# A change to a kernel

A Trainium2 kernel in raw Bass. Each change is traced through the code before it is run; then its result is given, and at the end why.

## The inputs

From the reference program:

~~~python
D_MODEL = 1024
BATCH = 1
SEQ = 256
DEPTH = 1
GRID_W = 64
CTX_LEN = 256
D_MIX = D_MODEL
CONV_CH = D_MIX // 2
CONV_WIDTH = 31
N_HEADS = 8
HEAD_DIM = (D_MIX - CONV_CH) // N_HEADS
ATTN_W = N_HEADS * HEAD_DIM
NA_ROWS = 8
NA_COLS = 16
QB_W = 16
KB_W = 32
N_EXPERTS = 16
D_EXPERT = 2048
EC_FACTOR = 2
N_MOD = 6
EPS = 1e-6
NEG_INF = -1e30
W_IN_COLS = 2 * CONV_CH + 3 * ATTN_W
DEPTH_2 = 2
CHUNK = 64
Q_BLOCK = 128
N_A_LAYERS = DEPTH_2 // 2
N_B_LAYERS = DEPTH_2 - N_A_LAYERS
NEG = -1e30
A_HEADS = 16
A_HEAD_DIM = D_MODEL // A_HEADS
IDX_HEADS = 8
IDX_DIM = 64
TOPK_MAX = 256
A_IN_COLS = A_HEADS * A_HEAD_DIM + 2 * A_HEAD_DIM + IDX_HEADS * IDX_DIM + IDX_DIM + IDX_HEADS
N_BUCKETS = 32
MAX_DISTANCE = 128
B_HEADS = 16
QK_NOPE = 64
QK_ROPE = 32
QK_DIM = QK_NOPE + QK_ROPE
V_DIM = 64
KV_LORA = 256
Q_LORA = 384
ROPE_THETA = 10000.0
D_FF = 4 * D_MODEL
_drawn_inputs = setup_inputs
def setup_inputs(seed=0):
    out = dict(first_inputs(seed))
    for name, value in second_inputs(seed + 1).items():
        if name != "x":
            out[name + "_2"] = value
    return out
def setup_inputs(seed=0):
    import zlib
    import numpy as np
    out = dict(_drawn_inputs(seed))
    spreads = {}
    factors = {'norm_mix_g': 3.491,
     'conv_b': 2.843,
     'conv_ln_g': 3.9,
     'conv_ln_b': 3.824,
     'rpb': 5.154,
     'norm_ffn_g': 2.805,
     'a_q_norm_2': 8.0,
     'a_k_norm_2': 8.0,
     'kv_norm_2': 8.0,
     'kv_lora_norm_2': 8.0,
     'k_norm_2': 8.0,
     'b_attn_norm_2': 8.0,
     'b_q_lora_norm_2': 8.0,
     'b_q_norm_2': 8.0}
    for name, (base, spread) in spreads.items():
        noise = np.random.default_rng([zlib.crc32(name.encode()), seed]).standard_normal(out[name].shape)
        drawn = base * np.exp(spread * noise) if base else spread * noise
        out[name] = jnp.asarray(drawn.astype(out[name].dtype))
    for name, factor in factors.items():
        out[name] = (out[name] * factor).astype(out[name].dtype)
    return out
~~~

## The kernel

This version passes the check below. Parts that the changes do not touch are left out, as marked.

~~~python
from contextlib import ExitStack
import numpy as np
import concourse.bass as bass
from concourse import mybir
F32 = mybir.dt.float32
F32R = mybir.dt.float32r
ALU = mybir.AluOpType
ACT = mybir.ActivationFunctionType
AX = mybir.AxisListType.X
P = 128
T = 256
NT = T // P
D = 1024
KD = D // P
# ... lines 15 to 17 left out
GRID_W = 64
# ... lines 19 to 22 left out
NA_ROWS, NA_COLS = 8, 16
HD = 64
RPB_R, RPB_C = 2 * NA_ROWS - 1, 2 * NA_COLS - 1
L_CTX = 256
N_EXP = 16
# ... lines 28 to 35 left out
N_BUCKETS = 32
REL = 2 * T - 1
QK_NOPE, QK_ROPE, QK_DIM = 64, 32, 96
# ... lines 39 to 41 left out
SLOT = 4096
# ... lines 43 to 48 left out
V_C, V_CC, V_MIX, V_FFN, V_A, V_KV, V_B, V_MLP = 0, 8, 16, 24, 32, 40, 48, 56
V_CB, V_LG, V_LB, V_KVL, V_QL, V_AQ, V_AK, V_KN, V_QN, V_END = 72, 76, 80, 84, 86, 89, 90, 91, 92, 93
# ... lines 51 to 72 left out
def bucket_rows():
    half, exact = N_BUCKETS // 2, N_BUCKETS // 4
# ... lines 75 to 80 left out
class Banks:
    def __init__(self, full, free, chunk_used):
        self.full, self.free, self.chunk_used = full, free, chunk_used
        self.fills, self.signals, self.at, self.last, self.marks = [0] * 8, [0] * 8, {}, 7, {}
    def add(self, name, chunk=None, among=range(8)):
# ... lines 86 to 88 left out
        self.last = b
# ... lines 90 to 96 left out
    def filled(self, name):
        b, _, n, chunk = self.at[name]
        return (self.full[b], n) if chunk is None else (self.chunk_used, chunk + 1)
# ... lines 100 to 107 left out
    def wait_all_free(self, eng, mark, among=range(8)):
        for b, n in enumerate(self.marks[mark]):
            if n and b in among:
# ... lines 111 to 113 left out
        self.eng, self.sem, self.n, self.turn = eng, sem, 0, 0
# ... lines 115 to 122 left out
def two_blocks(nc, I, out, rel_scratch):
    ctx = ExitStack()
    with ctx:
# ... lines 126 to 128 left out
        def sem(name):
            if name not in sems:
                sems[name] = ctx.enter_context(nc.semaphore(name))
            return sems[name]
        REGIONS = {"ring": [SLOTS, SLOT], "xn": [NT, D], "feat": [4096], "big": [6144], "mid": [4096], "low": [4096],
# ... lines 134 to 138 left out
        x = sb("x", [P, NT, D])
        brow = sb("brow", [P, 3, 512])
        vT = sb("vT", [P, V_END])
# ... lines 142 to 144 left out
        A1 = sb("A1", [P, 2, KD])
        A2 = sb("A2", [P, KD])
        B2 = sb("B2", [P, KD])
        wr = sb("wr", [P, KD, N_EXP])
        kn_bc = sb("kn_bc", [P, QK_ROPE])
        qn_bc = sb("qn_bc", [P, QK_ROPE])
# ... lines 151 to 167 left out
        ctxt = cut(low, 0, NT, D)
# ... lines 169 to 171 left out
        g1bc, g2y = cut(low, 0, D), low[:, 1024:1536]
# ... lines 173 to 188 left out
        G, Gw, gfin = cut(big, 0, NT, 512), cut(big, 1024, NT, 512), cut(big, 2048, D)
# ... lines 190 to 207 left out
        ckr, dq = cut(xnf, 0, NT, KV_LORA + QK_ROPE), cut(xnf, 576, NT, Q_LORA)
# ... lines 209 to 211 left out
        q_squares, k_squares = cut(browf, 0, NT, HEADS // 2, QK_DIM), cut(prob, 0, NT * HEADS, QK_NOPE)
# ... lines 213 to 218 left out
        w_mod, w_in, w_out = I["w_mod"][0], I["w_in"][0], I["w_out"][0]
        chunks = []
        def chunk(src):
            chunks.append(src)
            return len(chunks) - 1
        def mod_chunk(r, kp):
            return chunk(w_mod[2 * P * kp:2 * P * (kp + 1), 2048 * r:2048 * (r + 1)].rearrange("(k p) n -> p k n", p=P))
        mods = {(0, kp): mod_chunk(0, kp) for kp in range(4)}
# ... lines 227 to 234 stand in the diff
        chunks += [None] * (PER_EXP * N_EXP)
        FIRST_SPLIT = len(chunks)
        A_CUTS = [(1024, 1536), (1536, A_COLS), (0, 512), (512, 1024)]
        pa_c = [chunk(cols(I["a_w_in_2"][0], a, b)) for a, b in A_CUTS]
        wo2 = [chunk(cols(I["a_w_o_2"][0], 512 * n, 512 * (n + 1))) for n in range(2)]
        first_mlp = [len(chunks)]
        chunks += [None] * (2 * N_FC)
        dkv_c, dq_c = chunk(cols(I["w_dkv_2"], 0, KV_LORA + QK_ROPE)), chunk(cols(I["b_w_dq_2"][0], 0, Q_LORA))
        ukv_c = chunk(cols(I["w_ukv_2"], 0, HEADS * 2 * HD))
        uq_c = [chunk(cols(I["b_w_uq_2"][0], 768 * n, 768 * (n + 1))) for n in range(2)]
        wo3 = [chunk(cols(I["b_w_o_2"][0], 512 * n, 512 * (n + 1))) for n in range(2)]
# ... lines 246 to 249 left out
        def mlp_src(layer, c, down):
            if down:
                return I["mlp_w_down_2"][layer, bass.ds(c * FC, FC), :].rearrange("(k p) n -> p k n", p=P)
            return I["mlp_w_up_2"][layer, :, bass.ds(c * FC, FC)].rearrange("(k p) n -> p k n", p=P)
        early_split = list(proj.values())
# ... lines 255 to 261 left out
        def high_slot(n):
            return EARLY + early_split.index(n) % 2 if n < FIRST_EXP else (slot(n) + RAW) % SLOTS
        def loads(n):
            return slot_full[slot(n)], 16 * sum(1 for m in range(n + 1) if slot(m) == slot(n))
        def last_user(n, s):
            return max([m + 1 for m in range(n) if slot(m) == s or m in early_split and high_slot(m) == s], default=0)
        def split_no(n):
            return early_split.index(n) if n < FIRST_EXP else len(early_split) + n - FIRST_SPLIT
        def held(n, k):
            return ring[:, slot(n), :].rearrange("p (k n) -> p k n", k=k)
        def held_as(n, src):
            k, w = src.shape[1], src.shape[2]
            return ring[:, slot(n), 0:k * w].rearrange("p (k n) -> p k n", k=k)
        def loaded(n, width):
            return ring[:, slot(n), 0:width]
        def high(n, width):
            return ring_r[:, high_slot(n), 0:width]
        def low_part(n, width):
            return ring_r[:, slot(n), 0:width]
        def split_as(n, k, width):
            return tuple(v(n, k * width).rearrange("p (k n) -> p k n", k=k) for v in (high, low_part))
        def width_of(n):
            return SLOT if chunks[n] is None else chunks[n].shape[1] * chunks[n].shape[2]
        slot_full = [sem(f"slot_full{s}") for s in range(SLOTS)]
        chunk_used = sem("chunk_used")
        banks = Banks([sem(f"bank_full{b}") for b in range(8)], [sem(f"bank_free{b}") for b in range(8)], chunk_used)
        def group(*names, chunk=None, among=range(8)):
            for i, name in enumerate(names):
                banks.add(name, chunk if i == len(names) - 1 else None, among)
# ... lines 291 to 307 stand in the diff
        N_AT = 16
        MODS_AT = (2, 5, 8, 11)
        def attention_groups(pre, n, among=range(8)):
            group(f"{pre}S0", f"{pre}S1", among=among)
            for i in range(n + 1):
                if i + 2 < n:
                    group(f"{pre}S{i + 2}", among=among)
                if i < n:
                    group(f"{pre}T{i}", among=among)
                if i:
                    group(f"{pre}O{i - 1}", among=among)
        group("mod2", among=[7], chunk=mods[2, 3])
        attention_groups("na", N_AT, unmodded)
        group("modT2", "bc2", "bc3")
        def out_groups(name, cs):
            for n in range(2):
                group(f"{name}0{n}")
            for n in range(2):
                group(f"{name}1{n}", chunk=cs[n])
        out_groups("wo", wo1)
        banks.mark("sums")
        group(*(f"x2T{i}" for i in range(4)), "lg", "affT", "mkT", "pos", among=range(4))
        banks.mark("experts")
        group(*(f"hT{i}" for i in range(4)), among=range(6))
        for i in range(2):
            group(f"pa{i}0", f"pa{i}1", chunk=pa_c[i])
        group("qiT0", "qiT1", "wi", "kkT", "ix0", "ix1", "ix2", "ix3", "ix4", "ix5")
        for i in range(2, 4):
            group(f"pa{i}0", f"pa{i}1", chunk=pa_c[i])
        group(*(f"q2T{i}" for i in range(4)))
        attention_groups("sa", N_AT)
        out_groups("ao", wo2)
        group(*(f"m0T{i}" for i in range(4)))
        banks.mark("mlp0")
        group(*(f"bT{i}" for i in range(4)), among=range(6))
        group("ckr0", "ckr1", chunk=dkv_c)
        group("dq0", "dq1", chunk=dq_c)
        group("ckvT")
        group(*(f"ukv{t}{n}" for t in range(NT) for n in range(4)), chunk=ukv_c)
        group("dqT0", "dqT1")
        for n in range(2):
            group(*(f"uq{t}{2 * n + m}" for t in range(NT) for m in range(2)), chunk=uq_c[n])
        group(*(f"k3T{i}" for i in range(8)), *(f"q3T{i}" for i in range(8)))
        attention_groups("la", N_AT)
        out_groups("bo", wo3)
        group(*(f"m1T{i}" for i in range(4)))
# ... lines 354 to 359 left out
        def sparse_heads(i):
            first = 4 * (i % 8 // 2) + i % 2
            return slice(first, first + 3, 2)
        in_parts = [f"{g}{i}" for g, n in (("hT", 4), ("m0T", 4), ("bT", 4), ("bTq", 4)) for i in range(n)]
        in_parts += ["ckvT", "dqT0", "dqT1"] + [f"m1T{i}" for i in range(4)]
        def hi_out(name):
            return sem("hi_out"), in_parts.index(name) + 1
# ... lines 367 to 384 left out
        def drained(name):
            b, n, _, _ = banks.at[name]
            return banks.free[b], n + 1
        def bk(name):
            return bank[banks.bank(name)]
        GATE, UP, MISC, TURN = bank[0], bank[1], bank[2], bank[3]
        SUM = bank[4:8]
        def mvec(m, who, k):
            n = 2 * m + k // 4
            return modT[:, n // 4, k % 4, n % 4, who:who + 1]
        norms = {n: tuple(stat(NT) for _ in range(3)) for n in ("rx", "rc", "r2", "rf", "ra", "rm0", "rb", "rm1", "rkv", "rq", "rkr")}
# ... lines 396 to 403 left out
        kr, kr2 = (stat(NT * QK_ROPE).rearrange("p (t c) -> p t c", t=NT) for _ in range(2))
        block = ctx.enter_context(nc.Block())
        @block.sync
        def _(sp):
            def stream(n, src, reuse=0, turn=0):
                if last_user(n, slot(n)):
                    sp.wait_ge(chunk_used, last_user(n, slot(n)) + turn)
                sp.dma_start(held_as(n, src), src).then_inc(slot_full[slot(n)], 16)
            sp.dma_start(con[:, :], I["constants"]).then_inc(sem("ld_con"), 16)
            sp.dma_start(x[:, :, :], I["x"][0].rearrange("(t p) d -> p t d", p=P)).then_inc(sem("ld_x"), 16)
            for n in range(proj["a"] + 1):
                stream(n, chunks[n])
            sp.dma_start(ctxt, I["ctx"][0].rearrange("(t p) d -> p t d", p=P)).then_inc(sem("ld_ctx"), 16)
            for n in range(proj["a"] + 1, FIRST_EXP):
                stream(n, chunks[n])
            def expert_src(e, i):
                if i < 8:
                    w = I["w_gate" if i < 4 else "w_up"][0, e, 2 * P * (i % 4):2 * P * (i % 4 + 1), :]
                else:
                    w = I["w_down"][0, e, 4 * P * (i - 8):4 * P * (i - 7), :]
# ... lines 424 to 448 left out
        def _(pool):
            pool.memset(brow[:, 0:2, :], 0.0).then_inc(sem("brow_zero"), 1)
            pool.memset(brow2, 0.0).then_inc(sem("brow_zero"), 1)
            for v, g in ((V_KN, I["k_norm_2"].rearrange("(a d) -> a d", a=1)), (V_QN, I["b_q_norm_2"])):
                pool.dma_start(v_rows[v:v + 1, 0:QK_DIM], g).then_inc(sem("ld_gains"), 16)
                pool.dma_start(v_rows[v:v + 1, QK_DIM:P], g[:, 0:P - QK_DIM]).then_inc(sem("ld_gains"), 16)
            def weights_low(n):
                width = width_of(n)
                pool.wait_ge(sem("w_high"), split_no(n) + 1)
                pool.tensor_tensor(low_part(n, width), loaded(n, width), high(n, width).bitcast(F32), ALU.subtract)\
                    .then_inc(sem("w_low_in"), 1)
            rpb = I["rpb"]
            def bias_rows(qr):
                for h in range(NA_HEADS):
                    p0 = GRID_W * (1 - qr % 2)
                    src = bass.AP(rpb.tensor, (h * RPB_R + NA_ROWS - 1 - qr) * RPB_C + NA_COLS - GRID_W,
# ... lines 465 to 471 stand in the diff
            pool.wait_ge(sem("x1"), 1)
            gf = I["norm_final_g"].rearrange("(a d) -> a d", a=1)
            pool.dma_start(gfin, gf.to_broadcast([P, D])).then_inc(sem("ld_gfin"), 16)
            pool.wait_ge(sem("xf"), NT)
            pool.wait_ge(sem("rel_saved"), 16)
            pool.dma_start(strips, bass.AP(rel_scratch.tensor, 0, [[1, P], [REL, HEADS], [1, 384]]))\
                .then_inc(sem("ld_strips"), 16)
            pool.wait_ge(sem("ld_strips"), 16)
            for t in range(NT):
# ... lines 481 to 483 left out
                pool.tensor_tensor(b, strips[:, :, P * (1 - t):P * (1 - t) + n],
                                   selm[:, t, 0:n].unsqueeze(1).to_broadcast([P, HEADS, n]), ALU.add).then_inc(sem("sa_bias"), 1)
# ... lines 486 to 488 left out
        def _(act):
            link = Link(act, sem("act_order"))
            def rows(v, src, r):
                act.dma_start(v_rows[v:v + r, :], src.rearrange("(r c) -> r c", c=P)).then_inc(sem("ld_rows"), 16)
            for v, c in ((V_C, I["c"][0]), (V_CC, I["c_ctx"])):
                act.dma_start(v_rows[v:v + 8, :], c.rearrange("(r c) -> r c", c=P)).then_inc(sem("ld_c"), 16)
            rows(V_MIX, I["norm_mix_g"][0], 8)
            rows(V_FFN, I["norm_ffn_g"][0], 8)
            rows(V_A, I["a_attn_norm_2"][0], 8)
            rows(V_KV, I["kv_norm_2"], 8)
            rows(V_B, I["b_attn_norm_2"][0], 8)
            rows(V_MLP, I["mlp_norm_2"].rearrange("l d -> (l d)"), 16)
            rows(V_CB, I["conv_b"][0], 4)
            rows(V_LG, I["conv_ln_g"][0], 4)
            rows(V_LB, I["conv_ln_b"][0], 4)
            rows(V_KVL, I["kv_lora_norm_2"], 2)
            rows(V_QL, I["b_q_lora_norm_2"][0], 3)
            for v, name in ((V_AQ, "a_q_norm_2"), (V_AK, "a_k_norm_2")):
                for half in range(2):
                    act.dma_start(v_rows[v:v + 1, HD * half:HD * (half + 1)], I[name]).then_inc(sem("ld_rows"), 16)
            act.dma_start(onehot[0:N_BUCKETS, :], I["bucket_rows"]).then_inc(sem("ld_rel"), 16)
            act.dma_start(rel_tab[0:N_BUCKETS, :], I["rel_bias_2"]).then_inc(sem("ld_rel"), 16)
            act.dma_start(cw_rows[0:TAPS, :], I["conv_w"][0]).then_inc(sem("ld_cw"), 16)
            act.wait_ge(sem("brow_zero"), 2)
            b_mod = I["b_mod"][0].rearrange("(r j c) -> j r c", r=3, j=4)
# ... lines 514 to 522 stand in the diff
                ss, rs, _ = norms[name]
                for t in range(NT):
                    for w in ready(t) if ready else ():
                        act.wait_ge(*w)
                    link(act.activation(junk[:, t, 0:width], src[:, t, 0:width], ACT.Square, accum_out=ss[:, t:t + 1]))
                    act.activation(rs[:, t:t + 1], ss[:, t:t + 1], ACT.Sqrt, bias=eps, scale=1.0 / width)\
                        .then_inc(sem(name + "_root"), 1)
            def residual_done(name):
# ... lines 531 to 533 left out
            act.activation(sc[:, :, 0:2].rearrange("p k w -> p w k"),
                           vT[:, 0:2 * KD].rearrange("p (w k) -> p w k", w=2), ACT.Silu).then_inc(sem("silu_c"), 1)
            act.wait_ge(sem("eps"), 1)
            act.wait_ge(sem("ld_x"), 16)
            rms("rx", x, xn, D)
            act.wait_ge(*drained("rel"))
            act.dma_start(rel_scratch, rel_rows[0:HEADS, :]).then_inc(sem("rel_saved"), 16)
            def weights_high(n, b=0):
                width = width_of(n)
                full, count = loads(n)
                act.wait_ge(full, b * (16 * 6 // RAW) + count)
                if last_user(n, high_slot(n)):
                    act.wait_ge(chunk_used, b * 6 + last_user(n, high_slot(n)))
                act.activation(high(n, width), loaded(n, width), ACT.Copy).then_inc(sem("w_high"), 1)
            def inputs_high(who, name):
                for i in range(4):
                    act.wait_ge(*banks.filled(f"{name}{i}"))
                    if who:
                        act.wait_ge(*banks.filled("cT3"))
                    for k in (2 * i, 2 * i + 1):
# ... lines 554 to 568 stand in the diff
                               ACT.Sigmoid).then_inc(banks.drain_sem(f"g{i}"), 1)
            weights_high(proj["k"])
            for i in range(2):
                act.wait_ge(*banks.filled(f"q{i}"))
                act.activation(qT1[:, 2 * i:2 * i + 2, :].rearrange("p a (t b) -> p (a t) b", t=NT)[:, :, ::-1],
                               bk(f"q{i}")[:, :].rearrange("p (a b) -> p a b", a=4), ACT.Copy, scale=HD ** -0.5).then_inc(banks.drain_sem(f"q{i}"), 1)
            weights_high(proj["v"])
            act.wait_ge(sem("rel_saved"), 16)
            for dst, name, order in ((kT1, "k", range(4)), (v1, "v", V_ORDER)):
                for i in order:
# ... lines 579 to 581 left out
                    act.activation(dst[:, i, :], bk(f"{name}{i}")[:, :], ACT.Copy)\
# ... lines 583 to 586 left out
            for i in range(2):
                act.wait_ge(*banks.filled(f"yT{i}"))
                for m in (2 * i, 2 * i + 1):
                    last = act.activation(mixT[:, m, :], bk(f"yT{i}")[:, (m % 2) * T:(m % 2 + 1) * T], ACT.Silu,
                                          bias=vT[:, V_LB + m:V_LB + m + 1], scale=vT[:, V_LG + m:V_LG + m + 1])
                last.then_inc(banks.drain_sem(f"yT{i}"), 1)
            def attend(pre, step, out, signal):
# ... lines 594 to 600 left out
                def output(i):
                    dst, src = out(i)
                    act.wait_ge(*banks.filled(f"{pre}O{i}"))
                    act.activation(dst, src, ACT.Copy).then_inc(signal(i), 1)
                exp(0)
                for i in range(N_AT):
# ... lines 607 to 611 left out
                    act.activation(pT[i % 4][:, 0:n, :], bk(f"{pre}T{i}")[:, 0:n * P].rearrange("p (a b) -> p a b", a=n),
                                   ACT.Copy).then_inc(banks.drain_sem(f"{pre}T{i}"), 1)
# ... lines 614 to 617 left out
            def parts_high(name, dst, n=4, v=None):
                for i in range(n):
                    act.wait_ge(*banks.filled(f"{name}{i}"))
                    if v is None:
                        last = act.activation(dst[0][:, 2 * i:2 * i + 2, :],
                                              bk(f"{name}{i}")[:, :].rearrange("p (a b) -> p a b", a=2), ACT.Copy)
                    else:
                        for k in (2 * i, 2 * i + 1):
                            last = act.activation(dst[0][:, k, :], bk(f"{name}{i}")[:, (k % 2) * T:(k % 2 + 1) * T], ACT.Copy,
                                                  scale=vT[:, v + k:v + k + 1])
                    last.then_inc(sem("hi_out"), 1)
            def mlp_units(layer):
                n0 = 2 * N_FC * layer
                def units(c, turn=0):
                    for half in range(2):
                        if half == 0:
# ... lines 634 to 636 left out
                        if n0 + 2 * c + half >= 2:
                            act.wait_ge(sem("ml_unit"), 2 * turn + (n0 + 2 * c + half - 1))
                        act.activation(relu_sb[half], bank[half][:, :], ACT.Relu).then_inc(sem("ml_relu"), 1)
                weights_high(first_mlp[layer] + 1)
                weights_high(first_mlp[layer] + 2)
                units(0)
                weights_high(first_mlp[layer] + 3)
                units(1)
                with act.Fori(0, (N_FC - 2) // 3) as b:
                    for i in range(3):
                        n = mlp_chunk(layer, 2 + i, False)
                        weights_high(n + 1, b)
                        weights_high(n + 2, b)
                        units(2 + i, 3 * b)
            warm_root()
            rms("r2", x, xn, D, lambda t: [(sem("x1"), t + 1)])
# ... lines 653 to 668 left out
            for t in range(NT):
                act.wait_ge(sem("rf_ss"), t + 1)
                act.activation(rs[:, t:t + 1], ss[:, t:t + 1], ACT.Sqrt, bias=eps, scale=1.0 / D).then_inc(sem("rf_root"), 1)
            weights_high(pa_c[0])
            rms("ra", x, xn, D, lambda t: [(sem("xf"), t + 1)])
            weights_high(pa_c[1])
            parts_high("hT", hA2, v=V_A)
            weights_high(pa_c[2])
            def project_out(i):
                a, b = A_CUTS[i]
                act.wait_ge(*banks.filled(f"pa{i}1"))
                act.activation(pa[:, 1, a:b], bk(f"pa{i}1")[:, 0:b - a], ACT.Copy).then_inc(banks.drain_sem(f"pa{i}1"), 1)
# ... lines 681 to 708 left out
            rms("rb", x, xn, D, lambda t: [(sem("xm0"), t + 1)])
# ... lines 710 to 732 left out
            weights_high(uq_c[0])
            latents_high("ckvT", ckvT, V_KVL, 0, 2)
            rms("rq", dq, cut(prob, 512, NT, Q_LORA), Q_LORA, lambda t: [drained(f"dq{t}")])
            weights_high(uq_c[1])
            for n in range(4):
                act.wait_ge(*banks.filled(f"ukv1{n}"))
                act.activation(kv[:, 1, 4 * n:4 * n + 4, :], bk(f"ukv1{n}")[:, :].rearrange("p (a b) -> p a b", a=4),
                               ACT.Copy).then_inc(banks.drain_sem(f"ukv1{n}"), 1)
# ... lines 741 to 743 left out
            for half in range(2):
                if half:
                    act.wait_ge(sem("q3_ss"), half)
                for t in range(NT):
                    for m in range(2):
                        g, h = f"uq{t}{2 * half + m}", 8 * half + 4 * m
                        src = bk(g)[:, 0:4 * QK_DIM].rearrange("p (a b) -> p a b", a=4)
                        act.wait_ge(*banks.filled(g))
                        act.activation(Q3[:, t, h:h + 4, :], src, ACT.Copy)
                        act.activation(q_squares[:, t, 4 * m:4 * m + 4, :], src, ACT.Square).then_inc(banks.drain_sem(g), 1)
                head_rms("q3", HEADS, 1.0 / QK_DIM, half + 1)
                weights_high(wo3[half])
            act.wait_ge(sem("qk_gain"), 1)
            def heads_out(name, dst, v, pairs):
                for i in pairs:
                    act.wait_ge(*banks.filled(f"{name}{i}"))
                    act.activation(dst[0:QK_DIM, 2 * i:2 * i + 2, :],
                                   bk(f"{name}{i}")[0:QK_DIM, :].rearrange("p (a b) -> p a b", a=2), ACT.Copy,
                                   scale=vT[0:QK_DIM, v:v + 1]).then_inc(banks.drain_sem(f"{name}{i}"), 1)
            heads_out("k3T", kT3, V_KN, range(8))
            heads_out("q3T", qT3, V_QN, range(4))
            weights_high(first_mlp[1])
            attend("la", pair_step, lambda i: la_out(i, 0), lambda i: sem("la_hi"))
            warm_root()
            rms("rm1", x, xn, D, residual_done("bo"))
# ... lines 769 to 771 left out
        def _(pe):
            def need(n, turn=0):
                full, count = loads(n)
# ... lines 775 to 779 left out
            def turn_tokens(src, name, n=4, order=ident, ready=None):
                for t in range(NT):
                    if ready:
                        pe.wait_ge(sem(ready), t + 1)
                    for i in range(n):
                        if t == 0:
                            banks.wait_free(pe, f"{name}{i}")
                        for k in (2 * i, 2 * i + 1):
                            c = (k % 2) * T + t * P
                            last = pe.transpose(bk(f"{name}{i}")[:, c:c + P], src[:, t, k * P:(k + 1) * P], order)
                        if t == NT - 1:
                            end(last, f"{name}{i}")
# ... lines 792 to 797 left out
            def need_split(n, turn=0):
                if n < FIRST_EXP:
                    pe.wait_ge(sem("w_low_in"), split_no(n) + 1)
# ... lines 801 to 818 left out
            end(pe.transpose(bk("vT")[:, 0:V_END], v_rows[0:V_END, :], ident[0:V_END, 0:V_END]), "vT")
            def mod_products(r, kp):
                n = mods[r, kp]
                need(n)
                if kp == 0:
                    banks.wait_free(pe, f"mod{r}")
                for kk in range(2):
                    k = 2 * kp + kk
                    for j in range(4):
                        last = pe.matmul(bk(f"mod{r}")[32 * j:32 * j + 32, :], sc[:, k, :],
                                         held(n, 2)[:, kk, 512 * j:512 * j + 512], start=(k == 0), stop=(k == KD - 1))
                used(last)
# ... lines 831 to 837 left out
            for kp in range(3):
                mod_products(0, kp)
            pe.wait_ge(sem("ld_rel"), 32)
            last = pe.matmul(bk("rel")[0:HEADS, 0:REL], rel_tab[0:N_BUCKETS, :], onehot[0:N_BUCKETS, :], start=True, stop=True)
            end(last, "rel")
            pe.wait_ge(sem("ld_cw"), 16)
            for m in range(4):
                last = pe.transpose(bk("cw")[:, m * P:m * P + TAPS], cw_rows[0:TAPS, m * P:(m + 1) * P],
                                    ident[0:TAPS, 0:TAPS])
            end(last, "cw")
# ... lines 848 to 854 stand in the diff
                tiles = [(m, h) for m in range(4) for h in inputs]
                for i, (m, h) in enumerate(tiles):
                    g = f"{name}{i // 2}"
                    if i % 2 == 0:
                        banks.wait_free(pe, g)
                    for k in range(KD):
                        last = split_product(bk(g)[:, (i % 2) * T:(i % 2 + 1) * T],
# ... lines 862 to 864 left out
                        end(last, g)
            for name in "agqkv":
                if name == "k":
                    pe.wait_ge(*drained("cT3"))
                if name != "v":
                    feature_major(name, proj[name], hx if name == "k" else hx[0:1])
                else:
# ... lines 872 to 885 stand in the diff
            pe.wait_ge(sem("conv_tap"), 4 * TAPS)
            for t in range(NT):
                banks.wait_free(pe, f"yc{t}")
                for m in range(4):
                    last = pe.transpose(bk(f"yc{t}")[:, m * P:(m + 1) * P], acc[:, m, t * P:(t + 1) * P], ident)
                end(last, f"yc{t}")
            pe.wait_ge(*drained("yc0"))
            pe.wait_ge(*drained("yc1"))
            turn_tokens(ytm, "yT", 2)
# ... lines 895 to 931 left out
            def na_between(i):
                if i in MODS_AT:
                    mod_products(2, MODS_AT.index(i))
# ... lines 935 to 945 left out
            turn_tokens(xn, "x2T", ready="r2_xn")
# ... lines 947 to 952 left out
            pe.wait_ge(sem("ld_wr"), 16)
            banks.wait_free(pe, "lg")
            for t in range(NT):
                for k in range(KD):
                    last = pe.matmul(bk("lg")[:, t * N_EXP:(t + 1) * N_EXP], hA[:, k, t * P:(t + 1) * P], wr[:, k, :],
# ... lines 958 to 1133 left out
            def turn_latents(name, k0, nk, src):
                banks.wait_free(pe, name)
                for k in range(nk):
                    for t in range(NT):
                        last = pe.transpose(bk(name)[:, k * T + t * P:k * T + (t + 1) * P],
                                            src[:, t, (k0 + k) * P:(k0 + k + 1) * P], ident)
# ... lines 1140 to 1158 left out
            for name, src, ready in (("k3T", K3, "k3"), ("q3T", Q3, "q3")):
                for i in range(8):
                    pe.wait_ge(sem(ready), 1 + (name == "q3T" and i >= 4))
                    banks.wait_free(pe, f"{name}{i}")
                    for j in range(2):
                        for t in range(NT):
                            c = j * T + t * P
                            last = pe.transpose(bk(f"{name}{i}")[0:QK_DIM, c:c + P], src[:, t, 2 * i + j, :], ident)
# ... lines 1167 to 1183 left out
            turn_tokens(xn, "m1T", ready="rm1_xn")
# ... lines 1185 to 1188 left out
        def _(dve):
# ... lines 1190 to 1192 left out
            def normed(name, dst, src, width, t):
                _, rs, rr = norms[name]
                dve.wait_ge(sem(name + "_root"), t + 1)
                link(dve.reciprocal(rr[:, t:t + 1], rs[:, t:t + 1]))
                return dve.tensor_scalar(dst[:, t, 0:width], src[:, t, 0:width], rr[:, t:t + 1], None, ALU.mult)
            def lo_part(dst, k, src, v):
                return dve.scalar_tensor_tensor(out=dst[1][:, k, :], in0=src, scalar=vT[:, v + k:v + k + 1],
                                                in1=dst[0][:, k, :].bitcast(F32), op0=ALU.mult, op1=ALU.subtract)
            def parts_low(name, dst, n=4, v=None):
                for i in range(n):
                    dve.wait_ge(*hi_out(f"{name}{i}"))
                    if v is None:
                        last = dve.tensor_tensor(dst[1][:, 2 * i:2 * i + 2, :], split(bk(f"{name}{i}")[:, :], 2),
                                                 dst[0][:, 2 * i:2 * i + 2, :].bitcast(F32), ALU.subtract)
                    else:
                        for k in (2 * i, 2 * i + 1):
                            last = lo_part(dst, k, bk(f"{name}{i}")[:, (k % 2) * T:(k % 2 + 1) * T], v)
                    last.then_inc(banks.drain_sem(f"{name}{i}"), 1)
            def plain(name, dst, n):
                for i in range(n):
                    dve.wait_ge(*banks.filled(f"{name}{i}"))
                    dve.tensor_copy(dst[:, 2 * i:2 * i + 2, :], split(bk(f"{name}{i}")[:, :], 2))\
                        .then_inc(banks.drain_sem(f"{name}{i}"), 1)
            def weights_low(n, turn=0, part=0, of=1):
                width = width_of(n)
                cs = slice(width * part // of, width * (part + 1) // of)
                if part == 0:
                    dve.wait_ge(sem("w_high"), split_no(n) + 1 + turn)
                last = dve.tensor_tensor(low_part(n, width)[:, cs], loaded(n, width)[:, cs], high(n, width)[:, cs].bitcast(F32),
                                         ALU.subtract)
# ... lines 1223 to 1228 left out
            dve.tensor_copy(vT[:, 0:V_MIX], bk("cvec")[:, 0:V_MIX]).then_inc(banks.drain_sem("cvec"), 1)
            dve.wait_ge(*banks.filled("vT"))
            dve.tensor_copy(vT[:, V_MIX:], bk("vT")[:, V_MIX:V_END]).then_inc(banks.drain_sem("vT"), 1)
            dve.wait_ge(*drained("vT"))
            link(dve.memset(vT[QK_NOPE:QK_DIM, V_KN:V_QN + 1], 1.0))
            dve.tensor_scalar(vT[0:QK_DIM, V_QN:V_QN + 1], vT[0:QK_DIM, V_QN:V_QN + 1], QK_DIM ** -0.5, None, ALU.mult)\
                .then_inc(sem("qk_gain"), 1)
            for t in range(NT):
                normed("rx", xn, x, D, t).then_inc(sem("rx_xn"), 1)
            def mod_row(r):
                dve.wait_ge(*banks.filled(f"mod{r}"))
                dve.wait_ge(sem("ld_brow"), 64)
                dve.tensor_tensor(modrow[r], bk(f"mod{r}")[:, :], bias_row[r], ALU.add)\
                    .then_inc(banks.drain_sem(f"mod{r}"), 1)
            def mod_columns(r):
                dve.wait_ge(*banks.filled(f"modT{r}"))
                src = bk(f"modT{r}")[:, :].rearrange("p (c j g) -> p c j g", c=4, j=4)[:, :, :, 0:2]
                dve.tensor_copy(modT[:, r, :, :, :], src).then_inc(banks.drain_sem(f"modT{r}"), 1)
            def scale_vector(dst, m, who, v):
                for j in range(2):
                    n = 2 * m + j
                    last = dve.scalar_tensor_tensor(out=dst[:, 4 * j:4 * j + 4], in0=modT[:, n // 4, :, n % 4, who], scalar=1.0,
                                                    in1=vT[:, v + 4 * j:v + 4 * j + 4], op0=ALU.add, op1=ALU.mult)
                return last
            dve.wait_ge(*banks.filled("rel"))
            dve.tensor_copy(rel_rows[0:HEADS, :], bk("rel")[0:HEADS, 0:REL]).then_inc(banks.drain_sem("rel"), 1)
# ... lines 1255 to 1265 stand in the diff
                    h = bk(f"{name}{i}")
                    for k in (2 * i, 2 * i + 1):
                        cs = slice((k % 2) * T, (k % 2 + 1) * T)
                        last = dve.tensor_scalar(h[:, cs], h[:, cs], A1[:, who, k:k + 1], mvec(0, who, k), ALU.mult, ALU.add)
                    link(last)
# ... lines 1271 to 1289 stand in the diff
                def tap(b, j, out):
                    m = 2 * i + b
                    dve.wait_ge(sem("conv_tap"), n0 + 2 * j + (b - 1))
                    dve.scalar_tensor_tensor(out=out, in0=vpad[:, m, bass.ds(j, T)], scalar=cw[:, m, bass.ds(j, 1)],
                                             in1=run[b], op0=ALU.mult, op1=ALU.add).then_inc(sem("conv_tap"), 1)
                for b in range(2):
                    m = 2 * i + b
                    dve.tensor_scalar(run[b], vpad[:, m, 0:T], cw[:, m, 0:1], vT[:, V_CB + m:V_CB + m + 1],
                                      ALU.mult, ALU.add).then_inc(sem("conv_tap"), 1)
                with dve.Fori(1, TAPS - 1) as j:
                    for b in range(2):
# ... lines 1301 to 1306 stand in the diff
            mod_columns(1)
            def broadcast_row(i):
                dve.wait_ge(*banks.filled(f"bc{i}"))
                rows = slice(0, P) if i < 2 else slice(64 * (i - 2), 64 * (i - 1))
                dst = g1bc[:, 512 * i:512 * (i + 1)] if i < 2 else g2y[rows, :]
                dve.tensor_copy(dst, bk(f"bc{i}")[rows, :]).then_inc(banks.drain_sem(f"bc{i}"), 1)
            broadcast_row(0)
# ... lines 1314 to 1323 left out
            for t in range(NT):
                dve.tensor_scalar(ytm[:, t, :], bk(f"yc{t}")[:, :], ln_mv[:, 2 * t:2 * t + 1], ln_r[:, t:t + 1],
                                  ALU.subtract, ALU.mult).then_inc(banks.drain_sem(f"yc{t}"), 1)
            dve.wait_ge(sem("ld_bias"), 16 * NA_HEADS * T // GRID_W)
            for t in range(NT):
                v = bias[:, t, :, :].rearrange("p h (r c) -> p (h r) c", c=GRID_W)
                last = dve.tensor_tensor(v, v, colmask.unsqueeze(1).to_broadcast([P, 32, GRID_W]), ALU.add)
            link(last)
            def attend(pre, step, add_biases, out=None, between=None):
# ... lines 1333 to 1347 left out
                def low_outputs(i):
                    dve.wait_ge(sem(pre + "_hi"), i + 1)
                    hi, src = out(i, 0)
                    dve.tensor_tensor(out(i, 1)[0], src, hi.bitcast(F32), ALU.subtract).then_inc(banks.drain_sem(f"{pre}O{i}"), 1)
# ... lines 1352 to 1363 left out
            def na_bias(i, s):
                link(dve.tensor_tensor(s[:, 0, 0:T], s[:, 0, 0:T], bias[:, i // 8, i % 8, :], ALU.add))
# ... lines 1366 to 1372 left out
            scale_vector(A2[:, :], 4, 0, V_FFN)
            for j in range(2):
                n = 6 + j
                last = dve.tensor_copy(B2[:, 4 * j:4 * j + 4], modT[:, n // 4, :, n % 4, 0])
            link(last)
            for t in range(NT):
                for n in range(2):
# ... lines 1380 to 1384 left out
                    last = dve.tensor_tensor(xs, xs, tmp, ALU.add)
                    if n == 0:
                        link(last)
                    else:
                        last.then_inc(sem("x1"), 1)
                        dve.wait_ge(sem("x1"), t + 1)
                        normed("r2", xn, x, D, t).then_inc(sem("r2_xn"), 1)
            for i in range(4):
                dve.wait_ge(*banks.filled(f"x2T{i}"))
                for k in (2 * i, 2 * i + 1):
                    last = dve.tensor_scalar(hA[:, k, :], bk(f"x2T{i}")[:, (k % 2) * T:(k % 2 + 1) * T],
                                             A2[:, k:k + 1], B2[:, k:k + 1], ALU.mult, ALU.add)
# ... lines 1397 to 1401 left out
            dve.tensor_tensor(aff, aff, lg_r.unsqueeze(2).to_broadcast([P, NT, N_EXP]), ALU.mult).then_inc(sem("aff"), 1)
            def take_largest(values, rest, m8, n):
                src = values
                for _ in range(n // 8):
                    link(dve.max(m8, src))
                    link(dve.match_replace(rest, m8, src, TAKEN))
                    src = rest
# ... lines 1409 to 1419 left out
            link(dve.scalar_tensor_tensor(out=posm, in0=posm, scalar=-1.0, in1=mk, op0=ALU.add, op1=ALU.add))
            for t in range(NT):
                g3 = split(G[:, t, :], N_EXP)
                link(dve.tensor_tensor(g3, iota.unsqueeze(1).to_broadcast([P, N_EXP, CAP]),
# ... lines 1424 to 1449 left out
            for t in range(NT):
                dve.wait_ge(sem("rf_halves"), t + 1)
                dve.tensor_tensor(ss[:, t:t + 1], half_ss[:, t, 0:1], half_ss[:, t, 1:2], ALU.add).then_inc(sem("rf_ss"), 1)
            dve.wait_ge(sem("ld_gfin"), 16)
            for t in range(NT):
                dve.wait_ge(sem("rf_root"), t + 1)
                link(dve.reciprocal(rr[:, t:t + 1], rs[:, t:t + 1]))
                for d in range(2):
                    cs = slice(512 * d, 512 * d + 512)
# ... lines 1459 to 1461 left out
            for t in range(NT):
                normed("ra", xn, x, D, t).then_inc(sem("ra_xn"), 1)
# ... lines 1464 to 1473 left out
            def head_norm(at, heads, count):
# ... lines 1475 to 1478 left out
                dve.tensor_reduce(hs[0][:, 0:n], split(squares, n), AX, ALU.add).then_inc(sem("qk_ss"), 1)
# ... lines 1480 to 1539 left out
            def residual(name, norm):
                for t in range(NT):
                    for n in range(2):
# ... lines 1543 to 1546 left out
                        if n == 1:
                            for m in range(2):
                                dve.wait_ge(*drained(f"{name}{t}{m}"))
                            normed(norm, xn, x, D, t).then_inc(sem(norm + "_xn"), 1)
            def mlp(layer, done, norm=None):
                parts_low(f"m{layer}T", hA2, v=V_MLP + KD * layer)
                def units(c, blocks=0):
                    for half in range(2):
                        dve.wait_ge(sem("ml_relu"), 2 * blocks + (2 * N_FC * layer + 2 * c + half + 1))
# ... lines 1556 to 1559 left out
                        dve.tensor_tensor(lo, r, hi.bitcast(F32), ALU.subtract).then_inc(sem("ml_unit"), 1)
# ... lines 1561 to 1578 left out
                for t in range(NT):
# ... lines 1580 to 1587 left out
                    if norm:
                        dve.wait_ge(sem(done), t + 1)
                        normed(norm, xn, x, D, t).then_inc(sem(norm + "_xn"), 1)
# ... lines 1591 to 1600 left out
            def latents_out(name, dst, width):
                for t in range(NT):
                    dve.wait_ge(*banks.filled(f"{name}{t}"))
                    dve.tensor_copy(dst[:, t, :], bk(f"{name}{t}")[:, 0:width]).then_inc(banks.drain_sem(f"{name}{t}"), 1)
# ... lines 1605 to 1624 left out
            dve.wait_ge(sem("ld_kn"), 32)
            half = QK_ROPE // 2
# ... lines 1627 to 1663 left out
            for part in range(2):
# ... lines 1665 to 1683 left out
                dve.tensor_tensor(qr, qr, rot, ALU.add).then_inc(sem("q3"), 1)
# ... lines 1685 to 1720 left out
~~~

## The check

Each version is built for the chip and then run in the instruction-level simulator with its race detector on. The run must end, and the outputs must be finite and agree with the reference within bounds. A version can fail by a data race, a semaphore race, a deadlock, NaN or inf, wrong values, a read of memory that it has not written, or a refusal by the build. The simulator fills memory that was never written with NaN and refuses most reads of bytes that still belong to an earlier tile. The race detector takes semaphore waits and drains, with what follows from them, as order. Queue order serves between TensorE's matmuls and transposes, except in the row-tile case below; on another engine it does not order a compute instruction's write after an earlier compute instruction's read, whatever the distance. It also counts as data races, when nothing orders them, two engines on one PSUM bank and 32-partition quadrant, reads included; two matmuls from different row tiles of one tiling mode into one bank and quadrant; and two Pool instructions in which different Q7 cores both read or both write the same 16 partitions, the cores being counted from each operand's start partition. A wait on an engine's compute instruction covers its earlier compute instructions. Most reads of SBUF or PSUM bytes last written under another tensor's name are refused, padding included.

## Change 1, to the kernel above

~~~diff
--- before.py
+++ after.py
@@ -227,8 +227,10 @@
         proj = {}
         for i, name in enumerate("agqkv"):
             proj[name] = chunk(cols(w_in, 512 * i, 512 * (i + 1)))
-        for m in range(8):
-            mods[1 + m // 4, m % 4] = mod_chunk(1 + m // 4, m % 4)
+            if i:
+                mods[1, i - 1] = mod_chunk(1, i - 1)
+        for kp in range(4):
+            mods[2, kp] = mod_chunk(2, kp)
         wo1 = [chunk(cols(w_out, 512 * n, 512 * (n + 1))) for n in range(2)]
         FIRST_EXP = len(chunks)
         PER_EXP = 12
@@ -291,17 +293,17 @@
         group("cvec", "vT")
         group("mod0", chunk=mods[0, 3])
         group("rel", "cw", *(f"xT{i}" for i in range(4)), "modT0")
-        group(*(f"cT{i}" for i in range(4)), among=range(4, 8))
         CONV = (bank[4], bank[5])
         lower = range(4)
         group("a0", "a1", chunk=proj["a"], among=lower)
+        group(*(f"cT{i}" for i in range(4)), among=range(4, 8))
         group("g0", among=lower)
         group("g1", chunk=proj["g"], among=lower)
+        group("mod1", among=[6], chunk=mods[1, 3])
         group("q0", "q1", chunk=proj["q"], among=lower)
         group("k0", "k1", "k2", "k3", chunk=proj["k"], among=lower)
         V_ORDER = (2, 3, 0, 1)
         group(*(f"v{i}" for i in V_ORDER), chunk=proj["v"], among=lower)
-        group("mod1", among=[6], chunk=mods[1, 3])
         group("modT1", "bc0", "bc1", among=lower)
         unmodded = range(7)
         group("yc0", "yc1", "yT0", "yT1", among=unmodded)
@@ -465,7 +467,13 @@
                                   [[1, GRID_W], [RPB_C, T // GRID_W], [1, GRID_W]])
                     dst = bias[p0:p0 + GRID_W, qr // 2, h, :].rearrange("p (r c) -> p r c", c=GRID_W)
                     pool.dma_start(dst, src).then_inc(sem("ld_bias"), 16)
-            for name in "agqkv":
+            for half in range(2):
+                cs = slice(SLOT // 2 * half, SLOT // 2 * (half + 1))
+                pool.wait_ge(sem("a_high"), half + 1)
+                last = pool.tensor_tensor(low_part(proj["a"], SLOT)[:, cs], loaded(proj["a"], SLOT)[:, cs],
+                                          high(proj["a"], SLOT)[:, cs].bitcast(F32), ALU.subtract)
+            last.then_inc(sem("w_low_in"), 1)
+            for name in "gqkv":
                 weights_low(proj[name])
             for qr in range(4):
                 bias_rows(qr)
@@ -514,9 +522,6 @@
             for who in range(2):
                 act.dma_start(brow[who:who + 97:32, 0:2, :], b_mod[:, 0:2, :]).then_inc(sem("ld_brow"), 16)
                 act.dma_start(brow2[who:who + 97:32, :], b_mod[:, 2, :]).then_inc(sem("ld_brow"), 16)
-            act.dma_start(wr[:, :, :], I["w_router"][0].rearrange("(k p) e -> p k e", p=P)).then_inc(sem("ld_wr"), 16)
-            for dst, src in ((kn_bc, I["k_norm_2"].rearrange("(a d) -> a d", a=1)), (qn_bc, I["b_q_norm_2"])):
-                act.dma_start(dst[:, :], src[:, QK_NOPE:].to_broadcast([P, QK_ROPE])).then_inc(sem("ld_kn"), 16)
             def warm_root():
                 link(act.activation(warm, eps, ACT.Sqrt))
             def rms(name, src, junk, width, ready=None):
@@ -554,15 +559,23 @@
                         last = act.activation(hx[who][0][:, k, :], bk(f"{name}{i}")[:, (k % 2) * T:(k % 2 + 1) * T], ACT.Identity,
                                               bias=mvec(0, who, k), scale=A1[:, who, k:k + 1])
                     last.then_inc(sem("hx_hi"), 1)
-            weights_high(proj["a"])
-            act.wait_ge(sem("A1"), 1)
+            act.wait_ge(*loads(proj["a"]))
+            for half in range(2):
+                cs = slice(SLOT // 2 * half, SLOT // 2 * (half + 1))
+                last = act.activation(high(proj["a"], SLOT)[:, cs], loaded(proj["a"], SLOT)[:, cs], ACT.Copy)\
+                    .then_inc(sem("a_high"), 1)
+            act.wait_ge(sem("A1"), 4)
+            act.wait_ge(*drained("modT0"))
             inputs_high(0, "xT")
             act.wait_ge(sem("ld_ctx"), 16)
             act.wait_ge(sem("pad_zero"), 1)
             rms("rc", ctxt, cut(big, 0, NT, D), D)
             weights_high(proj["g"])
+            act.dma_start(wr[:, :, :], I["w_router"][0].rearrange("(k p) e -> p k e", p=P)).then_inc(sem("ld_wr"), 16)
+            for dst, src in ((kn_bc, I["k_norm_2"].rearrange("(a d) -> a d", a=1)), (qn_bc, I["b_q_norm_2"])):
+                act.dma_start(dst[:, :], src[:, QK_NOPE:].to_broadcast([P, QK_ROPE])).then_inc(sem("ld_kn"), 16)
+            weights_high(proj["q"])
             inputs_high(1, "cT")
-            weights_high(proj["q"])
             for i in range(2):
                 act.wait_ge(*banks.filled(f"g{i}"))
                 act.activation(sg[:, 2 * i:2 * i + 2, :], bk(f"g{i}")[:, :].rearrange("p (a b) -> p a b", a=2),
@@ -848,7 +861,6 @@
             turn_tokens(xn, "xT", ready="rx_xn")
             mod_products(0, 3)
             mod_turn(0)
-            turn_tokens(ctxt, "cT", ready="rc_xn")
             pe.wait_ge(*drained("xT3"))
             def feature_major(name, n, inputs):
                 need_split(n)
@@ -872,14 +884,16 @@
                     need_split(proj["v"])
                     for i in V_ORDER:
                         token_major_split(f"v{i}", hx[i // 2], split_as(proj["v"], KD, 512), (i % 2) * P, 512)
+                if name == "a":
+                    turn_tokens(ctxt, "cT", ready="rc_xn")
+                else:
+                    mod_products(1, "gqkv".index(name))
             def mod_broadcast(i):
                 n = (4, 5, 10, 11)[i]
                 j = n % 4
                 banks.wait_free(pe, f"bc{i}")
                 end(pe.matmul(bk(f"bc{i}")[:, :], ones[32 * j:32 * j + 1, :], modrow[n // 4][32 * j:32 * j + 1, :],
                               start=True, stop=True), f"bc{i}")
-            for kp in range(4):
-                mod_products(1, kp)
             mod_turn(1)
             mod_broadcast(0)
             mod_broadcast(1)
@@ -1255,11 +1269,16 @@
             dve.wait_ge(*banks.filled("cw"))
             dve.tensor_copy(cw[:, :, :], split(bk("cw")[:, :], 4)[:, :, 0:TAPS]).then_inc(banks.drain_sem("cw"), 1)
             mod_row(0)
+            dve.wait_ge(*banks.filled("modT0"))
+            turned = bk("modT0")[:, :].rearrange("p (c j g) -> p c j g", c=4, j=4)
+            for who in range(2):
+                for j in range(2):
+                    dve.scalar_tensor_tensor(out=A1[:, who, 4 * j:4 * j + 4], in0=turned[:, :, 2 + j, who], scalar=1.0,
+                                             in1=vT[:, V_MIX + 4 * j:V_MIX + 4 * j + 4], op0=ALU.add, op1=ALU.mult)\
+                        .then_inc(sem("A1"), 1)
+            dve.wait_ge(sem("A1"), 4)
             mod_columns(0)
             dve.wait_ge(*drained("modT0"))
-            scale_vector(A1[:, 0, :], 1, 0, V_MIX)
-            link(scale_vector(A1[:, 1, :], 1, 1, V_MIX))
-            dve.tensor_copy(B2[:, :], A1[:, 0, :]).then_inc(sem("A1"), 1)
             for who, name in enumerate(("xT", "cT")):
                 for i in range(4):
                     dve.wait_ge(sem("hx_hi"), 4 * who + i + 1)
@@ -1271,19 +1290,20 @@
                     dve.tensor_tensor(hx[who][1][:, 2 * i:2 * i + 2, :], split(h[:, :], 2),
                                       hx[who][0][:, 2 * i:2 * i + 2, :].bitcast(F32), ALU.subtract)\
                         .then_inc(banks.drain_sem(f"{name}{i}"), 1)
-                    if who == 0 and i == 2:
-                        for t in range(NT):
-                            normed("rc", ctxt, ctxt, D, t).then_inc(sem("rc_xn"), 1)
+                if who == 0:
+                    for t in range(NT):
+                        normed("rc", ctxt, ctxt, D, t).then_inc(sem("rc_xn"), 1)
             dve.wait_ge(sem("pad_zero"), 1)
             dve.wait_ge(*drained("cw"))
             dve.wait_ge(*drained("vT"))
             for name in ("cT0", "cT1"):
                 dve.wait_ge(*drained(name))
-            def conv(i):
+            def gated(i):
                 dve.wait_ge(*banks.filled(f"a{i}"))
                 dve.wait_ge(*drained(f"g{i}"))
                 dve.tensor_tensor(vpad[:, 2 * i:2 * i + 2, PAD:PAD + T], split(bk(f"a{i}")[:, :], 2),
                                   sg[:, 2 * i:2 * i + 2, :], ALU.mult).then_inc(banks.drain_sem(f"a{i}"), 1)
+            def conv(i):
                 dve.wait_ge(*drained(f"a{i}"))
                 n0 = 2 * TAPS * i
                 run = [CONV[i][:, T * b:T * (b + 1)] for b in range(2)]
@@ -1301,6 +1321,8 @@
                         tap(b, j, run[b])
                 for b in range(2):
                     tap(b, TAPS - 1, acc[:, 2 * i + b, :])
+            gated(0)
+            gated(1)
             conv(0)
             conv(1)
             mod_row(1)
~~~

### Trace

1. The hunks, in diff order.
- Chunk list: `mods[1, i - 1]` goes after each of g, q, k, v. This renumbers chunks and so moves ring slots.
- Bank groups: `cT*` move behind `a0`,`a1`; `mod1` (bank 6, chunk `mods[1, 3]`) moves ahead of `q0`.
- Pool: the low part of `a` is done in two halves that wait on the new semaphore `a_high`; the loop of `weights_low` is over "gqkv".
- ACT start: the `wr`, `kn_bc`, `qn_bc` DMAs leave this place.
- ACT: `weights_high(proj["a"])` becomes two half copies with `a_high`; waits on `A1` 4 and on drained `modT0`; the DMAs land here; `weights_high(proj["q"])` precedes `inputs_high(1, "cT")`.
- PE: the `cT` turn moves after `a`; `mod_products(1, kp)` follow g, q, k, v.
- DVE: `A1` is computed straight from the PSUM bank of `modT0`; the `B2` copy goes; the `rc` norm comes after all four xT groups; `gated` is split from `conv`.

2. Chunk numbers. `mods[0, 0..3]` are 0 to 3, a=4, g=5, `mods[1,0]`=6, q=7, `mods[1,1]`=8, k=9, `mods[1,2]`=10, v=11, `mods[1,3]`=12, `mods[2,*]`=13 to 16, `wo1`=17, 18, `FIRST_EXP`=19. Does PE consume in that order? The loop runs a, cT turn, g, `mod_products(1, 0)`, q, (1,1), k, (1,2), v, (1,3), with `"gqkv".index(name)` giving 0 to 3. `chunk_used` therefore reaches n+1 exactly after chunk n. `mod1` is filled at 13, its chunk 12 plus one. The order agrees.

3. Banks. The selection lines in `add` are left out. The `among` lists alone show that mod1 is in bank 6 and that cT holds banks 4 to 7; a, g, q, k, v stay in 0 to 3. PE reaches the groups in the order of the list: a, cT, g, mod1, q, k, v, modT1, bc0, bc1. Could `mod_products(1, 0)` write bank 6 under a live cT? At `kp == 0` it runs `banks.wait_free(pe, "mod1")`, and the DVE drains each cT group with `.then_inc(banks.drain_sem(f"{name}{i}"), 1)`. The conv banks 4 and 5 are guarded by the retained waits on drained cT0 and cT1. No overlap with mod1 follows.

4. The a weights. ACT waits `*loads(proj["a"])`, copies columns 0:2048 and 2048:4096, and raises `a_high` to 1, then 2. Pool waits `half + 1` before each half, subtracts, and the second instruction raises `w_low_in` to 1. PE's `need_split(a)` waits `w_low_in` ≥ 0+1. Both operands are SBUF, so Pool may take them. The increment is on the later Pool instruction, and under the check its wait covers the earlier one. For `a` itself the handshake is complete.

5. What did the removed `weights_high(proj["a"])` also signal? Its body ends in `.then_inc(sem("w_high"), 1)`. The replacement raises only `a_high`; the variable `last` it assigns has no following `then_inc(sem("w_high"), 1)`. The hunk is contiguous from there to `weights_high(proj["g"])`. Yet `split_no(n)` is still `early_split.index(n)`, and `early_split = list(proj.values())` still includes a: a=0, g=1, q=2, k=3, v=4. Pool still waits `sem("w_high"), split_no(n) + 1`: g needs 2, q needs 3, k needs 4, v needs 5. ACT now gives g→1, q→2, k→3, v→4. Each wait is one short.

6. Trip g. Pool waits `w_high` ≥ 2, which `weights_high(q)` meets. That call waits for `chunk_used` ≥ `last_user(7, high_slot(7))`; q shares its high slot with a, so the printed part gives 5, met when PE finishes a. The a product depends on xT, not on cT. Pool then makes g's low part, `w_low_in`=2, and PE runs g. This trip is only late.

7. Trip q. Pool needs 3, from `weights_high(proj["k"])`. ACT reaches it after cT and after the sigmoids of g0, g1, which PE has filled by step 6. k's high slot was g's, and `chunk_used` ≥ 6 is met. `w_high`=3, the low part of q follows, and PE runs q.

8. Trip k. Pool needs 4. ACT drains q0, q1, then runs `weights_high(proj["v"])`, whose high slot was q's: `chunk_used` ≥ 8, met. `w_high`=4, `w_low_in`=4, and PE runs k and `mod_products(1, 2)`.

9. Trip v, the last. Pool needs `w_high` ≥ 5 and the count is 4. Who gives the fifth? ACT next goes into `for dst, name, order in ((kT1, "k", range(4)), (v1, "v", V_ORDER))`, which copies out the v groups. These become full only after PE's v product; PE stands at `need_split(proj["v"])`, `w_low_in` ≥ 5; Pool gives that fifth only after `w_high` ≥ 5. The next printed `weights_high` on ACT is `weights_high(pa_c[0])`, with `split_no` 5, well after the v copies and the whole na attention. Lines 579 to 581 and 583 to 586 are left out, but unchanged; in the passing version the increments up to v had to count a, g, q, k, v as 1 to 5 and pa_c[0] as 6 for the waits to be right, so an extra increment hidden there would already have let DVE run ahead. The cycle is ACT → PE → Pool → ACT.

10. Is anything met earlier? `A1`: four DVE instructions raise it to 4, ACT waits 4, and then waits on drained `modT0`, which `mod_columns(0)` raises. Its `turned[:, :, 2 + j, who]` equals `modT[:, 0, :, n % 4, who]` for n=2+j, the same values as `scale_vector(…, 1, …)`. vT was waited for with drained vT before. One PSUM input and SBUF vT are legal for DVE. `B2` is written again from modT before the x2T use.

11. The ctx norm: `normed("rc", ...)` waits `rc_root`; PE's turn waits `rc_xn`. ACT's `rms("rc")` needs neither cT nor g. `gated(0)` and `gated(1)` wait for filled a and drained g, both reached by step 7, and `conv(i)` waits drained `a{i}`, so vpad is ordered. The moved DMAs write `wr`, `kn_bc`, `qn_bc`, whose readers wait `ld_wr` and `ld_kn`. These close.

12. Weighing. No unordered access was found ahead of the v trip. The missing `w_high` increment is certain on every schedule: the g, q and k waits are met by the next chunk's copy, and the v wait has no next copy in reach. The forecast is that Pool, PE and ACT stall on each other at the v projection, with DVE stopping later at `mod_row(1)`, since `mods[1, 3]` is never used.

Verdict before the run: it deadlocks (chance of passing: 3 in 100).

### Result

The version deadlocked.

~~~text
DeadlockException: Deadlock detected!
simulate(): machine quiescent with 6 timeline(s) still parked — deadlock:
  Core 0: ACT waits for PE, PE waits for PL, PL waits for ACT.
  The program has branches, so an instruction said to be still to come may never run.
  Core 0: ACT is stuck at I-561 (EventSemaphore, just before kernel.py:595): bank_full2 (Sem109) is 2 and must be >= 3. PE I-2075 (Matmult, kernel.py:819) would add 1, but comes 24 instructions after I-2051, where PE is stuck; 33 more instructions would add to it.
  Core 0: PE is stuck at I-2051 (EventSemaphore, just before kernel.py:817): w_low_in (Sem131) is 4 and must be >= 5. PL I-404 (TensorTensor, kernel.py:460) would add 1, but PL is stuck at it.
  Core 0: PL is stuck at I-404 (TensorTensor, kernel.py:460): w_high (Sem132) is 4 and must be >= 5. ACT I-716 (Activation, kernel.py:552) would add 1, but comes 91 instructions after I-561, where ACT is stuck; 32 more instructions would add to it.
  Core 0: DVE is stuck at I-5859 (EventSemaphore, just before kernel.py:1255): chunk_used (Sem106) is 11 and must be >= 13. PE I-2150 (Matmult, kernel.py:819) would add 1, but comes 96 instructions after I-2051, where PE is stuck; 52 more instructions would add to it.
  Core 0: SP is stuck at I-82 (DMACopy, kernel.py:413): chunk_used (Sem106) is 11 and must be >= 12. PE I-2150 (Matmult, kernel.py:819) would add 1, but comes 96 instructions after I-2051, where PE is stuck; 52 more instructions would add to it.
~~~

## Trying a fix

Steps 5 and 9 found it: PL is stuck at w_high 4 of 5, PE at w_low_in 4 of 5, and ACT at bank_full2 2 of 3. The half copies of `a` raise only `a_high`, while `split_no` still counts `a`. The second copy must supply that increment.

~~~diff
--- before.py
+++ after.py
@@ -470,5 +470,5 @@
             for half in range(2):
                 cs = slice(SLOT // 2 * half, SLOT // 2 * (half + 1))
-                pool.wait_ge(sem("a_high"), half + 1)
+                pool.wait_ge(sem("w_high" if half else "a_high"), 1)
                 last = pool.tensor_tensor(low_part(proj["a"], SLOT)[:, cs], loaded(proj["a"], SLOT)[:, cs],
                                           high(proj["a"], SLOT)[:, cs].bitcast(F32), ALU.subtract)
@@ -564,5 +564,5 @@
                 cs = slice(SLOT // 2 * half, SLOT // 2 * (half + 1))
                 last = act.activation(high(proj["a"], SLOT)[:, cs], loaded(proj["a"], SLOT)[:, cs], ACT.Copy)\
-                    .then_inc(sem("a_high"), 1)
+                    .then_inc(sem("w_high" if half else "a_high"), 1)
             act.wait_ge(sem("A1"), 4)
             act.wait_ge(*drained("modT0"))
~~~

`w_high` again counts a, g, q, k, v as 1 to 5, so each Pool wait names its own chunk's copy and v's wait is met before ACT needs the v groups. The first half keeps its early signal, and the second Pool half waits for the finished second copy. The main risk is something the stall hid: the bank order after v, with `mod1` moved ahead, or the renumbered ring slots. The printed waits appear to cover both. Chance of passing: 84 in 100.

The patched version passed the check.

The run confirms the restored count and shows no second fault; the patched version was not run on a chip. The patch cures the fault: `w_high` gains the real completion of the second copy, and both half handshakes remain, so nothing of the change is given up. By the printed lines, lowering the `w_high` targets in Pool's and DVE's `weights_low` by one should also serve, though that was not run, but not in `split_no`, which `w_low_in` shares. The forecast's "The printed waits appear to cover both" leaned on the left-out lines of `add` and `slot`.

## Why change 1 failed

A wait for at least a count needs that many increments that do not themselves depend on the wait being passed. The rule follows from the code and the message. Before the change, `weights_high(proj["a"])` protected these lines: its one increment kept the count of copies equal to the position in `early_split` plus one. A chip run, not run here, would hang too: the hang page of the Trainium skill names unsatisfiable semaphore waits as a cause.

The trace in hindsight. Step 5 found the lost increment, and step 9 decided the case by closing the cycle at v. The message agrees with both. Its `chunk_used` 11 agrees with the chunk numbers of step 2 (`mods[1, 2]` is 10), and DVE's need of 13 with the `mod1` count there and the stall forecast in step 12. Step 9's doubt about a hidden increment in the left-out lines is settled, since the message puts ACT's next one 91 instructions on. Step 3 leaned on the left-out lines of `add`, and steps 6 to 8 on the left-out `slot` lines. The patched version ran to its end with that bank order and chunk order.

To carry over. When a helper call is replaced by open-coded instructions with a new semaphore, list every increment the helper made and recount every wait on those semaphores, such as one whose target comes from a position in a list, through the last trip, where no later increment can make up the shortfall.
